# A change to a kernel

A Trainium2 kernel in Tile for eight cores. Each change is traced through the code before it is run; then its result is given, and at the end why.

## The inputs

From the reference program:

~~~python
D_MODEL = 1024
BATCH = 1
SEQ = 1024
DEPTH = 1
CHUNK = 64
D_MIX = 2 * D_MODEL
SSD_WIDTH = D_MIX // 2
SSD_HEAD_DIM = 64
SSD_HEADS = SSD_WIDTH // SSD_HEAD_DIM
SSD_GROUPS = 2
SSD_STATE = 128
SSD_HEADS_PER_GROUP = SSD_HEADS // SSD_GROUPS
CONV_WIDTH = 4
CONV_DIM = SSD_WIDTH + 2 * SSD_GROUPS * SSD_STATE
ATT_WIDTH = D_MIX - SSD_WIDTH
ATT_HEAD_DIM = 64
ATT_HEADS = ATT_WIDTH // (2 * ATT_HEAD_DIM)
ROT_DIM = ATT_HEAD_DIM // 4
ROPE_THETA = 500000.0
Q_BLOCK = 128
IN_DIM = SSD_WIDTH + CONV_DIM + SSD_HEADS + 3 * ATT_WIDTH
SPLITS = (SSD_WIDTH,
          SSD_WIDTH + CONV_DIM,
          SSD_WIDTH + CONV_DIM + SSD_HEADS,
          SSD_WIDTH + CONV_DIM + SSD_HEADS + ATT_WIDTH,
          SSD_WIDTH + CONV_DIM + SSD_HEADS + 2 * ATT_WIDTH)
D_FF = -(-8 * D_MODEL // (3 * 256)) * 256
EPS = 1e-6
kernel_name = "hybrid_ssd_diffattn_swiglu_layer"
_drawn_inputs = setup_float32
def setup_float32(seed: int = 0) -> dict:
    key = jax.random.key(0)
    ks = jax.random.split(key, 24)
    f32 = jnp.float32
    nrm = lambda k, shape, sc: jax.random.normal(k, shape, f32) * sc
    x = jax.random.normal(ks[0], (BATCH, SEQ, D_MODEL), f32)
    dt0 = jnp.exp(jax.random.uniform(ks[6], (DEPTH, SSD_HEADS), f32, math.log(1e-3), math.log(1e-1)))
    dt_bias = dt0 + jnp.log(-jnp.expm1(-dt0))
    a_log = jnp.log(jax.random.uniform(ks[7], (DEPTH, SSD_HEADS), f32, 1.0, 16.0))
    return {
        "x": x,
        "norm1_w": 1.0 + nrm(ks[1], (DEPTH, D_MODEL), 0.02),
        "w_in": nrm(ks[2], (DEPTH, D_MODEL, IN_DIM), D_MODEL ** -0.5),
        "conv_w": nrm(ks[3], (DEPTH, CONV_WIDTH, CONV_DIM), CONV_WIDTH ** -0.5),
        "conv_b": nrm(ks[4], (DEPTH, CONV_DIM), 0.02),
        "dt_bias": dt_bias,
        "a_log": a_log,
        "d_skip": 1.0 + nrm(ks[8], (DEPTH, SSD_HEADS), 0.1),
        "ssd_norm_w": 1.0 + nrm(ks[9], (DEPTH, SSD_WIDTH), 0.02),
        "q_norm_w": 1.0 + nrm(ks[10], (DEPTH, ATT_HEAD_DIM), 0.02),
        "k_norm_w": 1.0 + nrm(ks[11], (DEPTH, ATT_HEAD_DIM), 0.02),
        "lambda_q1": nrm(ks[12], (DEPTH, ATT_HEAD_DIM), 0.1),
        "lambda_k1": nrm(ks[13], (DEPTH, ATT_HEAD_DIM), 0.1),
        "lambda_q2": nrm(ks[14], (DEPTH, ATT_HEAD_DIM), 0.1),
        "lambda_k2": nrm(ks[15], (DEPTH, ATT_HEAD_DIM), 0.1),
        "subln_w": 1.0 + nrm(ks[16], (DEPTH, 2 * ATT_HEAD_DIM), 0.02),
        "w_out": nrm(ks[17], (DEPTH, D_MIX, D_MODEL), D_MIX ** -0.5),
        "norm2_w": 1.0 + nrm(ks[18], (DEPTH, D_MODEL), 0.02),
        "w_gate": nrm(ks[19], (DEPTH, D_MODEL, D_FF), D_MODEL ** -0.5),
        "w_up": nrm(ks[20], (DEPTH, D_MODEL, D_FF), D_MODEL ** -0.5),
        "w_down": nrm(ks[21], (DEPTH, D_FF, D_MODEL), D_FF ** -0.5),
    }
def setup_float32(seed=0):
    import zlib
    import numpy as np
    out = dict(_drawn_inputs(seed))
    spreads = {}
    factors = {'conv_b': 3.532,
     'ssd_norm_w': 4.993,
     'q_norm_w': 5.624,
     'k_norm_w': 6.006,
     'lambda_q2': 8.0,
     'subln_w': 6.074,
     'norm2_w': 5.006}
    for name, (base, spread) in spreads.items():
        noise = np.random.default_rng([zlib.crc32(name.encode()), seed]).standard_normal(out[name].shape)
        drawn = base * np.exp(spread * noise) if base else spread * noise
        out[name] = __import__('jax').numpy.asarray(drawn.astype(out[name].dtype))
    for name, factor in factors.items():
        out[name] = (out[name] * factor).astype(out[name].dtype)
    return out
def setup_inputs():
    return {k: jnp.asarray(v).astype(jnp.bfloat16) for k, v in setup_float32(0).items()}
~~~

## The kernel

This version passes the check below. Parts that the changes do not touch are left out, as marked.

~~~python
import math
from contextlib import ExitStack
import ml_dtypes
import numpy as np
import concourse.bass as bass
import concourse.tile as tile
from concourse import mybir
BF = mybir.dt.bfloat16
FR = mybir.dt.float32r
F32 = mybir.dt.float32
A = mybir.AluOpType
AF = mybir.ActivationFunctionType
AX = mybir.AxisListType
D = 1024
S = 1024
DFF = 2816
EPS = 1e-6
LAMBDA_INIT = 0.8 - 0.6 * math.exp(-0.3 * 0)
NEG = -30000.0
GROUPS = [list(range(8))]
def input_shard_spec():
    return {}
def _const_tables():
    t = np.arange(128)
    ident = np.eye(128, dtype=np.float32)
    triu = (t[:, None] <= t[None, :]).astype(np.float32)
    negm = np.where(t[:, None] > t[None, :], NEG, 0.0).astype(np.float32)
    ones = np.ones((128, 128), np.float32)
    arow = np.zeros((128, 128), np.float32)
    arow[0, :64] = 1.0
    brow = np.zeros((128, 128), np.float32)
    brow[0, 64:] = NEG
    cb = np.concatenate([ident, triu, negm, ones, arow, brow], axis=1).astype(ml_dtypes.bfloat16)
    pos = (np.arange(8)[None, :] * 128 + t[:, None]).astype(np.float32)
    inv = (500000.0 ** (-np.arange(0, 16, 2, dtype=np.float32) / 16.0)).astype(np.float32)
    ang = (pos[:, :, None] * inv[None, None, :]).astype(np.float32)
    cf = np.concatenate([np.cos(ang).reshape(128, 64), np.sin(ang).reshape(128, 64)], axis=1).astype(np.float32)
    return np.ascontiguousarray(cb), np.ascontiguousarray(cf)
def kernel(tc, ins, outs):
    nc = tc.nc
    ins = {k: v[tuple(slice(None) for _ in v.shape)] for k, v in ins.items()}
    V, G, SC, PE, SP = nc.vector, nc.gpsimd, nc.scalar, nc.tensor, nc.sync
    ctx = ExitStack()
    with ctx:
        stat = ctx.enter_context(tc.tile_pool(name="stat", bufs=1))
        arena = ctx.enter_context(tc.tile_pool(name="arena", bufs=1))
        big = ctx.enter_context(tc.tile_pool(name="psbig", bufs=2, space=bass.MemoryType.PSUM))
        pj = ctx.enter_context(tc.tile_pool(name="pspj", bufs=2, space=bass.MemoryType.PSUM))
        sm = ctx.enter_context(tc.tile_pool(name="pssm", bufs=2, space=bass.MemoryType.PSUM))
        def esize(dt):
            return 2 if dt == BF else 4
        class Zone:
            def __init__(self, lo, hi):
                self.cur, self.hi = lo, hi
            def __call__(self, name, shape, dt):
                n = (int(np.prod(shape[1:])) * esize(dt) + 31) // 32 * 32
                off = self.cur
                self.cur += n
                assert self.cur <= self.hi, (name, self.cur, self.hi)
                return arena.tile(shape, dt, name=name, offset=off)
        WB = 8 * DFF * 2
        z1, z2, z3 = Zone(0, WB), Zone(WB, 2 * WB), Zone(2 * WB, 3 * WB)
        Z4 = 3 * WB
        z4 = Zone(Z4, Z4 + 33024)
        def st(name, shape, dt):
            return stat.tile(shape, dt, name=name)
        def ps_sm(shape, dt):
            return sm.tile(shape, dt, name="sm", tag="sm")
        def ps_pj(shape, dt):
            return pj.tile(shape, dt, name="pj", tag="pj")
        def ps_big(shape=(128, 1024), dt=F32):
            return big.tile(list(shape), dt, name="big", tag="big")
        def order(after, before):
            tc.add_manual_dep(after.ins, before.ins.name,
                              mybir.DependencyInfo(mybir.DependencyClass.NoSync, mybir.DependencyReason.DATA), reason="act tables")
        cb_np, cf_np = _const_tables()
        cb_d = nc.inline_tensor(cb_np, name="cb_tab")
        cf_d = nc.inline_tensor(cf_np, name="cf_tab")
        fl_np = np.ones((8, 4), np.float32)
        fl_np[0] = 0.0
        fl_d = nc.inline_tensor(fl_np, name="fl_tab")
        id_d = nc.inline_tensor(np.eye(128, dtype=np.float32), name="id_tab")
        wo = st("wo", [128, 16, 1024], BF)
        yr = st("yr", [128, 16, 128], BF)
        cb = st("cb", [128, 768], BF)
        ident, triu, negm, ones = (cb[:, i * 128:(i + 1) * 128] for i in range(4))
        arow, brow = cb[0:1, 512:640], cb[0:1, 640 + 64:768]
        rows = st("rows", [42, 128], BF)
        vec = st("vec", [128, 42], F32)
        xin = st("xin", [128, 1024], BF)
        idf = st("idf", [128, 128], F32)
        eps = st("eps", [128, 4], F32)
        flag = st("flag", [3, 1], F32)
        mhalf = st("mhalf", [128, 8], F32)
        xraw = z1("xraw", [128, 8, 1024], BF)
        wst = z1("wst", [128, 8, 5 * 128], BF)
        wbc = z1("wbc", [128, 8, 528], BF)
        wch = {m: z1("w" + m, [128, 8, 128], FR) for m in "xz"}
        rowsN = z1("rowsN", [8, 128], BF)
        rowsQ = z1("rowsQ", [3, 128], BF)
        xT = z2("xT", [128, 8, 1024], FR)
        wq = z2("wq", [128, 8, 384], FR)
        bcr = z4("bcr", [128, 8, 260], BF)
        zr = z4("zr", [128, 1024], BF)
        xs = z4("xs", [128, 1024], BF)
        gT = z4("gT", [128, 1024], BF)
        off_e = z4.cur
        hown = z4("hown", [128, 1024], BF)
        halo = z4("halo", [3, 1024], BF)
        xTo = z4("xTo", [128, 8, 132], BF)
        rbc = z1("rbc", [128, 4, 132], BF)
        cbc = z4("cbc", [128, 4, 128], BF)
        sbc = z4("sbc", [128, 4, 128], BF)
        bcs = z4("bcs", [128, 8, 260], BF)
        off_f = z4.cur
        rb = z4("rb", [128, 1024], F32)
        rawx = z4("rawx", [128, 1032], BF)
        ct = [z4("ct%d" % i, [128, 1024], BF) for i in range(2)]
        psp = SP.partition_id()
        wv = ins["w_in"][0].rearrange("(k p) c -> p k c", p=128)
        xv = ins["x"][0].rearrange("(t p) d -> p t d", p=128)
        slot = {m: i for i, m in enumerate("qkvxz")}
        offs = {"z": psp * 128, "x": psp * 128 + 1024, "q": psp * 128 + 2576, "k": psp * 128 + 3600, "v": psp * 128 + 4624}
        def ws(m):
            return wst[:, :, slot[m] * 128:(slot[m] + 1) * 128]
        def wload(m):
            SP.dma_start(out=ws(m), in_=wv[:, :, bass.ds(offs[m], 128)])
        SP.dma_start(out=xin[:], in_=ins["x"][0][bass.ds(psp * 128, 128), :])
        SP.dma_start(out=halo[:], in_=ins["x"][0][bass.ds((psp + 7) % 8 * 128 + 125, 3), :])
        SP.dma_start(out=cb[:, 0:128], in_=cb_d[:, 0:128])
        SP.dma_start(out=rowsN[:], in_=ins["norm1_w"][0].rearrange("(r c) -> r c", c=128))
        SP.dma_start(out=flag[:], in_=fl_d[bass.ds(psp, 1), 0:3].rearrange("a b -> b a"))
        for h in range(2):
            SP.dma_start(out=wbc[:, 4 * h:4 * h + 4, :], in_=wv[:, 4 * h:4 * h + 4, 2048:2576])
        for t in range(4):
            SP.dma_start(out=xraw[:, t, :], in_=xv[:, t, :])
        wload("x")
        for t in range(4, 8):
            SP.dma_start(out=xraw[:, t, :], in_=xv[:, t, :])
        wload("z")
        for m in "qkv":
            wload(m)
        SP.dma_start(out=cb[:, 128:768], in_=cb_d[:, 128:768])
        cf = z3("cf", [128, 2, 8, 8], F32)
        wrope = z3("wrope", [128, 2, 16], BF)
        lamv = z3("lamv", [128, 4, 64], BF)
        hv = st("hv", [128, 16], BF)
        ha = st("ha", [128, 2], BF)
        for j in range(4):
            SC.dma_start(out=rows[17 + 4 * j:21 + 4 * j, :], in_=ins["conv_w"][0][j:j + 1, 1024:1536].rearrange("a (b c) -> (a b) c", b=4))
        SC.dma_start(out=rows[33:37, :], in_=ins["conv_b"][:, 1024:1536].rearrange("a (b c) -> (a b) c", b=4))
        SC.dma_start(out=hv[:], in_=ins["dt_bias"].to_broadcast([128, 16]))
        pg = G.partition_id()
        G.dma_start(out=rows[37:41, :], in_=ins["conv_w"][0][:, bass.ds(pg * 128, 128)])
        G.dma_start(out=rows[41:42, :], in_=ins["conv_b"][:, bass.ds(pg * 128, 128)])
        G.dma_start(out=rows[16:17, :].rearrange("a (b c) -> a b c", b=2),
                    in_=ins["d_skip"][:, bass.ds(pg * 2, 2)].unsqueeze(2).to_broadcast([1, 2, 64]))
        G.dma_start(out=rows[0:8, :], in_=ins["norm2_w"][0].rearrange("(r c) -> r c", c=128))
        G.dma_start(out=rows[8:16, :], in_=ins["ssd_norm_w"][0].rearrange("(r c) -> r c", c=128))
        G.dma_start(out=ha[:], in_=ins["a_log"][:, bass.ds(pg * 2, 2)].to_broadcast([128, 2]))
        G.dma_start(out=wrope[:, 0, :], in_=ins["q_norm_w"][:, 0:16].to_broadcast([128, 16]))
        G.dma_start(out=wrope[:, 1, :], in_=ins["k_norm_w"][:, 0:16].to_broadcast([128, 16]))
        G.dma_start(out=cf[:].rearrange("p a b c -> p (a b c)"), in_=cf_d[:, :])
        G.dma_start(out=idf[:], in_=id_d[:, :])
        G.dma_start(out=rowsQ[0:1, :].rearrange("a (b c) -> a b c", b=2), in_=ins["q_norm_w"].unsqueeze(1).to_broadcast([1, 2, 64]))
        G.dma_start(out=rowsQ[1:2, :].rearrange("a (b c) -> a b c", b=2), in_=ins["k_norm_w"].unsqueeze(1).to_broadcast([1, 2, 64]))
        G.dma_start(out=rowsQ[2:3, :], in_=ins["subln_w"])
        for i, n in enumerate(("lambda_q1", "lambda_k1", "lambda_q2", "lambda_k2")):
            G.dma_start(out=lamv[:, i, :], in_=ins[n].to_broadcast([128, 64]))
# ... lines 170 to 172 left out
        pre = [SC.preload_act_table_set(tab6)]
        def act6(out, in_, func, **kw):
            i = SC.activation(out, in_, func, **kw)
            order(i, pre[-1])
            last6[0] = i
            return i
        last6 = [None]
        def rstd(out_ap, ss_ap, scale):
            act6(out_ap, ss_ap, AF.Ln, scale=scale, bias=eps[0:out_ap.shape[0], 0:1])
            act6(out_ap, out_ap, AF.Exp, scale=-0.5)
        sqx = z3("sqx", [128, 1024], BF)
        ssx = st("ssx", [128, 8], F32)
        rs = st("rs", [128, 8], F32)
        n1ps = ps_sm([128, 8], BF)
        PE.transpose(n1ps[:], rowsN[:], ident[0:8, 0:8])
        n1 = st("n1", [128, 8], F32)
        V.tensor_copy(n1[:], n1ps[:])
        sso = st("sso", [128, 2], F32)
        rso = st("rso", [128, 2], F32)
        V.memset(sso[:], 1.0)
        SC.activation(sqx[:], xin[:], AF.Square, accum_out=sso[:, 0:1])
        SC.activation(sqx[0:3, :], halo[:], AF.Square, accum_out=sso[0:3, 1:2])
        rstd(rso[:], sso[:], 1.0 / D)
# ... lines 196 to 205 left out
        for blk in range(4):
# ... lines 207 to 225 left out
        V.tensor_copy(bcs[:, :, 256:258], dt8)
        V.tensor_tensor(bcs[:, :, 258:260], dt8, bcs[:, :, 256:258], A.subtract)
        vps = ps_sm([128, 42], BF)
        PE.transpose(vps[:], rows[:], ident[0:42, 0:42])
        V.tensor_copy(vec[:], vps[:])
        for blk in range(4):
            V.tensor_scalar(cbc[:, blk, :], rbc[:, blk, 3:131], vec[:, 17 + 12 + blk:17 + 13 + blk], vec[:, 33 + blk:34 + blk], A.mult, A.add)
            for j in range(1, 4):
                c_ = 17 + (3 - j) * 4 + blk
                V.scalar_tensor_tensor(cbc[:, blk, :], rbc[:, blk, 3 - j:131 - j], vec[:, c_:c_ + 1], cbc[:, blk, :], A.mult, A.add)
        silus = [SC.activation(sbc[:], cbc[:], AF.Silu)]
        order(silus[0], last6[0])
        for g in range(2):
            V.tensor_copy(bcs[:, 4 * g:4 * g + 4, 0:256].rearrange("p s (t c) -> p s t c", t=2),
                          sbc[:, g::2, :].unsqueeze(1).to_broadcast([128, 4, 2, 128]))
        with tc.collective(replica_groups=GROUPS, shared_outs=[bcr[:]], sems=1) as cc:
            inc = cc.remote_dma_broadcast_einops(bcr[:], bcs[:], remote_sem=cc.sems[0], rearrange="R p S c -> S p R c")
            cc.wait_inc(cc.sems[0], inc, acquire=[bcr[:]])
        def xtile(t):
            SC.activation(sqx[:], xraw[:, t, :], AF.Square, accum_out=ssx[:, t:t + 1])
            ps = (ps_sm if t % 2 else ps_pj)([128, 8, 128], BF)
            for k in range(8):
                PE.transpose(ps[:, k, :], xraw[:, t, k * 128:(k + 1) * 128], ident)
            V.tensor_tensor(xT[:, :, t * 128:(t + 1) * 128], ps[:], n1[:].unsqueeze(2).to_broadcast([128, 8, 128]), A.mult)
        off_qk = z3.cur
        qk = z3("qk", [128, 8, 256], F32)
        v = z3("v", [128, 8, 128], BF)
        qT = z3("qT", [128, 1024], FR)
        kT = z3("kT", [128, 1024], FR)
        sq = z3("sq", [128, 2, 256], F32)
        ab = z3("ab", [128, 2, 2, 64], F32)
        ssq = st("ssq", [128, 8, 4], F32)
        rq = st("rq", [128, 8, 4], F32)
        tcos = z3("tcos", [128, 8, 2, 16], F32)
        tsin = z3("tsin", [128, 8, 2, 16], F32)
        qkv_w = st("qkvw", [128, 2], F32)
        subv = st("subv", [128, 1], F32)
        def tables():
            qps = ps_sm([128, 4], BF)
            PE.transpose(qps[:, 0:3], rowsQ[:], ident[0:3, 0:3])
            tc.keep_in_program_order(V.tensor_copy(qkv_w[:], qps[:, 0:2]))
            V.tensor_scalar(subv[:], qps[:, 2:3], 1.0 - LAMBDA_INIT, None, A.mult)
            V.memset(qkv_w[0:16, :], 1.0)
            V.memset(qkv_w[64:80, :], 1.0)
            V.tensor_scalar(qkv_w[:, 0:1], qkv_w[:, 0:1], 0.125, None, A.mult)
            for tab, src in ((tcos, cf[:, 0]), (tsin, cf[:, 1])):
                for h in range(2):
                    G.tensor_tensor(tab[:, :, :, h * 8:(h + 1) * 8], src.unsqueeze(2).to_broadcast([128, 8, 2, 8]),
                                    wrope[:, :, h * 8:(h + 1) * 8].unsqueeze(1).to_broadcast([128, 8, 2, 8]), A.mult)
        def qkv_mm(t):
            ps = (ps_sm if t % 2 else ps_pj)([128, 384], F32)
            for k in range(8):
                PE.matmul(ps[:], lhsT=xT[:, k, t * 128:(t + 1) * 128], rhs=wq[:, k, :], start=k == 0, stop=k == 7)
            SC.activation(qk[:, t, :], ps[:, 0:256], AF.Copy, scale=rs[:, t:t + 1])
            SC.activation(v[:, t, :], ps[:, 256:384], AF.Copy, scale=rs[:, t:t + 1])
        def qk_norm(p):
            ts = slice(2 * p, 2 * p + 2)
            q_ = qk[:, ts, :]
            G.tensor_tensor(sq[:], q_, q_, A.mult)
            V.tensor_reduce(ssq[:, ts, :], sq[:].rearrange("p t (g d) -> p t g d", d=64), AX.X, A.add)
            rstd(rq[:, ts, :], ssq[:, ts, :], 1.0 / 64)
            q4 = q_.rearrange("p t (g d) -> p t g d", d=64)
            V.tensor_tensor(q4, q4, rq[:, ts, :].unsqueeze(3).to_broadcast([128, 2, 4, 64]), A.mult)
            rp = q4[:, :, :, 0:16]
            ca = ab[:, 0].rearrange("p t (g d) -> p t g d", d=16)
            sa = ab[:, 1].rearrange("p t (g d) -> p t g d", d=16)
            for gs in range(2):
                g2 = slice(2 * gs, 2 * gs + 2)
                V.tensor_tensor(ca[:, :, g2], rp[:, :, g2], tcos[:, ts, gs, :].unsqueeze(2).to_broadcast([128, 2, 2, 16]), A.mult)
                V.tensor_tensor(sa[:, :, g2], rp[:, :, g2], tsin[:, ts, gs, :].unsqueeze(2).to_broadcast([128, 2, 2, 16]), A.mult)
            V.tensor_tensor(rp[:, :, :, 0:8], ca[:, :, :, 0:8], sa[:, :, :, 8:16], A.subtract)
            V.tensor_tensor(rp[:, :, :, 8:16], ca[:, :, :, 8:16], sa[:, :, :, 0:8], A.add)
        def qk_trans(p):
            pT = ps_sm([128, 2, 256], F32)
            for a in range(2):
                for i in range(2):
                    PE.transpose(pT[:, a, i * 128:(i + 1) * 128], qk[:, 2 * p + i, a * 128:(a + 1) * 128], idf[:])
            sl = slice(p * 256, (p + 1) * 256)
            SC.activation(qT[:, sl], pT[:, 0, :], AF.Copy, scale=qkv_w[:, 0:1])
            V.tensor_scalar(kT[:, sl], pT[:, 1, :], qkv_w[:, 1:2], None, A.mult)
        for t in range(8):
            xtile(t)
            if t % 2:
                pr = slice(t - 1, t + 1)
                G.tensor_scalar(rs[:, pr], ssx[:, pr], 1.0 / D, EPS, A.mult, A.add)
                G.tensor_tensor(rs[:, pr], rs[:, pr], mhalf[:, 0:2], A.pow)
# ... lines 312 to 324 left out
        def load(out, in_):
            i = SP.dma_start(out=out, in_=in_)
            if len(bulk) >= 2:
                tc.add_manual_dep(i.ins, bulk[-2].ins.name,
                                  mybir.DependencyInfo(mybir.DependencyClass.Sync, mybir.DependencyReason.DATA), reason="pace")
            bulk.append(i)
# ... lines 331 to 334 left out
        for k in range(0, 16, 2):
            load(wo[:, k:k + 2, :], wov[:, k:k + 2, :])
        G.memset(rawx[:, 0:8], 0.0)
        for m in "xz":
            for hf in range(2):
                hs = slice(hf * 512, (hf + 1) * 512)
                ps = ps_pj([128, 512], F32)
                for k in range(8):
                    PE.matmul(ps[:], lhsT=wch[m][:, k, :], rhs=xT[:, k, hs], start=k == 0, stop=k == 7)
                dst = zr[:, hs] if m == "z" else rawx[:, 8 + hf * 512:520 + hf * 512]
                V.tensor_tensor(dst, ps[:], rb[:, hs], A.mult)
            if m == "x":
                V.tensor_scalar(ct[1][:], rawx[:, 8:1032], vec[:, 40:41], vec[:, 41:42], A.mult, A.add)
                for j in range(1, 4):
                    V.tensor_scalar(ct[0][:], rawx[:, 8 - j:1032 - j], vec[:, 40 - j:41 - j], None, A.mult)
                    V.tensor_tensor(ct[1][:], ct[1][:], ct[0][:], A.add)
        for d_, s_ in ((xs, ct[1]), (zr, zr)):
            silus.append(SC.activation(d_[:], s_[:], AF.Silu))
            order(silus[-1], silus[-2])
        pre.append(SC.preload_act_table_set(tab6))
        order(pre[-1], silus[-1])
        na = st("na", [128, 2], F32)
        act6(na[:], ha[:], AF.Exp)
# ... lines 358 to 362 left out
        off_p1 = z3.cur + 4096
        Pm = [[z3("P%d%d" % (i, j), [128, 1024], BF) for j in range(2)] for i in range(2)]
        WT = [z3("WT%d" % i, [128, 8, 128], BF) for i in range(2)]
        dg = [[st("dg%d%d" % (i, j), [128, 128], BF) for j in range(2)] for i in range(2)]
        on = z3("on", [128, 8, 128], BF)
        yT = z3("yT", [128, 1024], BF)
        osq = z3("osq", [128, 128], BF)
        am = st("am", [128, 8, 8], F32)
        oss = st("oss", [128, 16], F32)
        def scores(b):
            w = (b + 1) * 128
            P_ = Pm[b % 2]
            if b < 4:
                t_ = ps_big((128, 2, 512))
                sc = [t_[:, 0, :], t_[:, 1, :]]
            else:
                sc = [ps_big()[:] for _ in range(2)]
            for lo in range(0, w, 512):
                hi = min(w, lo + 512)
                for j in range(2):
                    hs = slice(64 * j, 64 * j + 64)
                    PE.matmul(sc[j][:, lo:hi], lhsT=qT[hs, b * 128:(b + 1) * 128], rhs=kT[hs, lo:hi], start=True, stop=hi != w)
            for j in range(2):
                PE.matmul(sc[j][:, w - 64:w], lhsT=arow, rhs=brow, start=False, stop=True)
            if b < 4:
                V.tensor_reduce(am[:, b, 0:2], t_[:, :, 0:w], AX.X, A.max, negate=True)
            for j in range(2):
                if b >= 4:
                    V.tensor_reduce(am[:, b, j:j + 1], sc[j][:, 0:w], AX.X, A.max, negate=True)
                act6(P_[j][:, 0:w], sc[j][:, 0:w], AF.Exp, bias=am[:, b, j:j + 1],
                                            accum_out=am[:, b, 2 + j:3 + j])
            V.reciprocal(am[:, b, 4:6], am[:, b, 2:4])
            G.tensor_scalar(dg[b % 2][0][:], ident, am[:, b, 4:5], None, A.mult)
            G.tensor_scalar(dg[b % 2][1][:], ident, am[:, b, 5:6], nlam[:], A.mult, A.mult)
        def values(b):
            n = b % 2
            for lo in range(0, b + 1, 4):
                hi = min(b + 1, lo + 4)
                wps = ps_sm([128, 4, 128], F32)
                for kb in range(lo, hi):
                    for j in range(2):
                        PE.matmul(wps[:, kb - lo, :], lhsT=Pm[n][j][:, kb * 128:(kb + 1) * 128], rhs=dg[n][j][:],
                                  start=j == 0, stop=j == 1)
                if lo == 0:
                    SC.activation(WT[n][:, lo:hi, :], wps[:, 0:hi - lo, :], AF.Copy)
                else:
                    V.tensor_copy(WT[n][:, lo:hi, :], wps[:, 0:hi - lo, :])
            ops = ps_sm([128, 128], F32)
            for kb in range(b + 1):
                PE.matmul(ops[:], lhsT=WT[n][:, kb, :], rhs=v[:, kb, :], start=kb == 0, stop=kb == b)
            V.tensor_copy(on[:, b, :], ops[:])
            SC.activation(osq[:], on[:, b, :], AF.Square, accum_out=oss[:, b:b + 1])
        def att_out(hf):
            b0 = 4 * hf
            rstd(oss[:, 8 + b0:12 + b0], oss[:, b0:b0 + 4], 1.0 / 128)
            o_ = on[:, b0:b0 + 4, :]
            V.tensor_tensor(o_, o_, oss[:, 8 + b0:12 + b0].unsqueeze(2).to_broadcast([128, 4, 128]), A.mult)
            tps = ps_sm([128, 512], BF)
            for i in range(4):
                PE.transpose(tps[:, i * 128:(i + 1) * 128], on[:, b0 + i, :], ident)
            SC.activation(yT[:, b0 * 128:b0 * 128 + 512], tps[:], AF.Copy, scale=subv[:])
# ... lines 424 to 454 left out
        BT = ov2("BT", [128, 8, 128], BF)
        stb = ov2("stb", [128, 8, 128], BF)
        stf = arena.tile([128, 8, 128], F32, name="stf", offset=off_p1)
        def decay(q):
            dps = ps_pj([128, 4, 128], F32)
            for i in range(4):
                ix = q * 4 + i
# ... lines 462 to 531 left out
        rg = st("rg", [128, 4], F32)
        def wout_ssd():
            SC.activation(ysq[:], yr[:, 0:8, :], AF.Square)
            gss = ps_pj([128, 2], F32)
            for r in range(8):
                g = r // 4
                PE.matmul(gss[:, g:g + 1], lhsT=ysq[:, r, :], rhs=ones[:, 0:1], start=r % 4 == 0, stop=r % 4 == 3)
            V.tensor_tensor(yn[:], yr[:, 0:8, :], vec[:, 8:16].unsqueeze(2).to_broadcast([128, 8, 128]), A.mult)
            rstd(rg[:, 2:4], gss[:], 1.0 / 512)
            for g in range(2):
                for hf in range(2):
                    hs = slice(hf * 512, (hf + 1) * 512)
                    gp = ps_pj([128, 512], F32)
                    for r in range(4 * g, 4 * g + 4):
                        PE.matmul(gp[:], lhsT=yn[:, r, :], rhs=wo[:, r, hs], start=r == 4 * g, stop=r == 4 * g + 3)
                    V.scalar_tensor_tensor(x2[:, hs], gp[:], rg[:, 2 + g:3 + g], xin[:, hs] if g == 0 else x2[:, hs], A.mult, A.add)
        tables()
        V.tensor_copy(wq[:, :, 0:128], ws("q"))
        SC.activation(wq[:, :, 128:256], ws("k"), AF.Copy)
        G.tensor_copy(wq[:, :, 256:384], ws("v"))
        qkv_mm(0)
# ... lines 553 to 564 left out
        qkv_mm(4)
# ... lines 566 to 570 left out
        qkv_mm(6)
# ... lines 572 to 580 left out
        with tc.collective(replica_groups=GROUPS, shared_outs=[yr[:]], sems=2) as cc:
# ... lines 582 to 584 left out
            lp = z3("lp", [128, 2, 64], F32)
            ls = st("ls", [128, 4], F32)
            nlam = st("nlam", [128, 1], F32)
            for i in range(2):
                lp_i = V.scalar_tensor_tensor(lp[:, i, :], lamv[:, 2 * i, :], 1.0, lamv[:, 2 * i + 1, :], A.mult, A.mult,
                                       accum_out=ls[:, i:i + 1])
                tc.keep_in_program_order(lp_i)
            act6(ls[:, 2:4], ls[:, 0:2], AF.Exp)
            V.tensor_scalar(nlam[:], ls[:, 3:4], ls[:, 2:3], -LAMBDA_INIT, A.subtract, A.add)
            scores(0)
            for b in range(1, 8):
                scores(b)
                values(b - 1)
                if b == 4:
                    att_out(0)
                if b == 6:
                    wout_ssd()
            values(7)
            att_out(1)
            inc = cc.remote_dma_broadcast_einops(yr[:, 8:16, :], yT[:].rearrange("p (s c) -> p s c", s=8),
                                                 remote_sem=cc.sems[1], rearrange="R p S c -> S p R c")
            cc.wait_inc(cc.sems[1], inc, acquire=[yr[:, 8:16, :]])
        wg = arena.tile([128, 8, DFF], BF, name="wg", offset=0)
        wu = arena.tile([128, 8, DFF], BF, name="wu", offset=WB)
        wd1 = arena.tile([128, 22, 1024], BF, name="wd1", offset=2 * WB)
# ... lines 610 to 622 left out
        for hf in range(2):
# ... lines 624 to 656 left out
        og = arena.tile([128, 4, 8, 256], BF, name="og", offset=0)
# ... lines 658 to 668 left out
~~~

## The check

Each version is built for the chip and then run in the instruction-level simulator with its race detector on. The run must end, and the outputs must be finite and agree with the reference within bounds. A version can fail by a data race, a semaphore race, a deadlock, NaN or inf, wrong values, a read of memory that it has not written, or a refusal by the build. The simulator fills memory that was never written with NaN and refuses most reads of bytes that still belong to an earlier tile. Tile gives a tile its slot at its first write; tiles of one tag take their slots in the order in which the code first writes them, while other ready work may be reordered; a deadlock over slots is found when the kernel is built. The race detector takes semaphore waits and drains, with what follows from them, as order. Queue order serves between TensorE's matmuls and transposes, except in the row-tile case below; on another engine it does not order a compute instruction's write after an earlier compute instruction's read, whatever the distance. It also counts as data races, when nothing orders them, two engines on one PSUM bank and 32-partition quadrant, reads included; two matmuls from different row tiles of one tiling mode into one bank and quadrant; and two Pool instructions in which different Q7 cores both read or both write the same 16 partitions, the cores being counted from each operand's start partition. A wait on an engine's compute instruction covers its earlier compute instructions. Most reads of SBUF or PSUM bytes last written under another tensor's name are refused, padding included.

## Change 1, to the kernel above

~~~diff
--- before.py
+++ after.py
@@ -84,9 +84,12 @@
         yr = st("yr", [128, 16, 128], BF)
         cb = st("cb", [128, 768], BF)
         ident, triu, negm, ones = (cb[:, i * 128:(i + 1) * 128] for i in range(4))
-        arow, brow = cb[0:1, 512:640], cb[0:1, 640 + 64:768]
-        rows = st("rows", [42, 128], BF)
-        vec = st("vec", [128, 42], F32)
+        arow, brow, brow_all = cb[0:1, 512:640], cb[0:1, 640 + 64:768], cb[0:1, 640:768]
+        rowsB = st("rowsB", [20, 128], BF)
+        rows = st("rows", [22, 128], BF)
+        vec = st("vec", [128, 22], F32)
+        vecB = st("vecB", [128, 20], F32)
+        onesr = st("onesr", [65, 128], FR)
         xin = st("xin", [128, 1024], BF)
         idf = st("idf", [128, 128], F32)
         eps = st("eps", [128, 4], F32)
@@ -109,13 +112,13 @@
         halo = z4("halo", [3, 1024], BF)
         xTo = z4("xTo", [128, 8, 132], BF)
         rbc = z1("rbc", [128, 4, 132], BF)
-        cbc = z4("cbc", [128, 4, 128], BF)
+        z4.cur += 1024
         sbc = z4("sbc", [128, 4, 128], BF)
         bcs = z4("bcs", [128, 8, 260], BF)
         off_f = z4.cur
         rb = z4("rb", [128, 1024], F32)
         rawx = z4("rawx", [128, 1032], BF)
-        ct = [z4("ct%d" % i, [128, 1024], BF) for i in range(2)]
+        z4.cur += 4096
         psp = SP.partition_id()
         wv = ins["w_in"][0].rearrange("(k p) c -> p k c", p=128)
         xv = ins["x"][0].rearrange("(t p) d -> p t d", p=128)
@@ -125,48 +128,49 @@
             return wst[:, :, slot[m] * 128:(slot[m] + 1) * 128]
         def wload(m):
             SP.dma_start(out=ws(m), in_=wv[:, :, bass.ds(offs[m], 128)])
+        cf = z3("cf", [128, 2, 8, 8], F32)
+        wrope = z3("wrope", [128, 2, 16], BF)
+        lamv = z3("lamv", [128, 4, 64], BF)
+        hv = st("hv", [128, 16], BF)
+        ha = st("ha", [128, 2], BF)
         SP.dma_start(out=xin[:], in_=ins["x"][0][bass.ds(psp * 128, 128), :])
+        SP.dma_start(out=cb[:, 0:128], in_=cb_d[:, 0:128])
         SP.dma_start(out=halo[:], in_=ins["x"][0][bass.ds((psp + 7) % 8 * 128 + 125, 3), :])
-        SP.dma_start(out=cb[:, 0:128], in_=cb_d[:, 0:128])
-        SP.dma_start(out=rowsN[:], in_=ins["norm1_w"][0].rearrange("(r c) -> r c", c=128))
-        SP.dma_start(out=flag[:], in_=fl_d[bass.ds(psp, 1), 0:3].rearrange("a b -> b a"))
         for h in range(2):
             SP.dma_start(out=wbc[:, 4 * h:4 * h + 4, :], in_=wv[:, 4 * h:4 * h + 4, 2048:2576])
+        SP.dma_start(out=flag[:], in_=fl_d[bass.ds(psp, 1), 0:3].rearrange("a b -> b a"))
         for t in range(4):
             SP.dma_start(out=xraw[:, t, :], in_=xv[:, t, :])
         wload("x")
         for t in range(4, 8):
             SP.dma_start(out=xraw[:, t, :], in_=xv[:, t, :])
         wload("z")
+        SP.dma_start(out=cb[:, 128:768], in_=cb_d[:, 128:768])
+        SP.dma_start(out=cf[:].rearrange("p a b c -> p (a b c)"), in_=cf_d[:, :])
+        SP.dma_start(out=wrope[:, 0, :], in_=ins["q_norm_w"][:, 0:16].to_broadcast([128, 16]))
+        SP.dma_start(out=wrope[:, 1, :], in_=ins["k_norm_w"][:, 0:16].to_broadcast([128, 16]))
         for m in "qkv":
             wload(m)
-        SP.dma_start(out=cb[:, 128:768], in_=cb_d[:, 128:768])
-        cf = z3("cf", [128, 2, 8, 8], F32)
-        wrope = z3("wrope", [128, 2, 16], BF)
-        lamv = z3("lamv", [128, 4, 64], BF)
-        hv = st("hv", [128, 16], BF)
-        ha = st("ha", [128, 2], BF)
+        SP.dma_start(out=idf[:], in_=id_d[:, :])
+        SP.dma_start(out=rowsQ[0:1, :].rearrange("a (b c) -> a b c", b=2), in_=ins["q_norm_w"].unsqueeze(1).to_broadcast([1, 2, 64]))
+        SP.dma_start(out=rowsQ[1:2, :].rearrange("a (b c) -> a b c", b=2), in_=ins["k_norm_w"].unsqueeze(1).to_broadcast([1, 2, 64]))
+        SP.dma_start(out=rowsQ[2:3, :], in_=ins["subln_w"])
+        SC.dma_start(out=rowsN[:], in_=ins["norm1_w"][0].rearrange("(r c) -> r c", c=128))
         for j in range(4):
-            SC.dma_start(out=rows[17 + 4 * j:21 + 4 * j, :], in_=ins["conv_w"][0][j:j + 1, 1024:1536].rearrange("a (b c) -> (a b) c", b=4))
-        SC.dma_start(out=rows[33:37, :], in_=ins["conv_b"][:, 1024:1536].rearrange("a (b c) -> (a b) c", b=4))
-        SC.dma_start(out=hv[:], in_=ins["dt_bias"].to_broadcast([128, 16]))
+            SC.dma_start(out=rowsB[4 * j:4 * j + 4, :], in_=ins["conv_w"][0][j:j + 1, 1024:1536].rearrange("a (b c) -> (a b) c", b=4))
+        SC.dma_start(out=rowsB[16:20, :], in_=ins["conv_b"][:, 1024:1536].rearrange("a (b c) -> (a b) c", b=4))
         pg = G.partition_id()
-        G.dma_start(out=rows[37:41, :], in_=ins["conv_w"][0][:, bass.ds(pg * 128, 128)])
-        G.dma_start(out=rows[41:42, :], in_=ins["conv_b"][:, bass.ds(pg * 128, 128)])
+        G.dma_start(out=hv[:], in_=ins["dt_bias"].to_broadcast([128, 16]))
+        G.dma_start(out=rows[17:21, :], in_=ins["conv_w"][0][:, bass.ds(pg * 128, 128)])
+        G.dma_start(out=rows[21:22, :], in_=ins["conv_b"][:, bass.ds(pg * 128, 128)])
         G.dma_start(out=rows[16:17, :].rearrange("a (b c) -> a b c", b=2),
                     in_=ins["d_skip"][:, bass.ds(pg * 2, 2)].unsqueeze(2).to_broadcast([1, 2, 64]))
         G.dma_start(out=rows[0:8, :], in_=ins["norm2_w"][0].rearrange("(r c) -> r c", c=128))
         G.dma_start(out=rows[8:16, :], in_=ins["ssd_norm_w"][0].rearrange("(r c) -> r c", c=128))
         G.dma_start(out=ha[:], in_=ins["a_log"][:, bass.ds(pg * 2, 2)].to_broadcast([128, 2]))
-        G.dma_start(out=wrope[:, 0, :], in_=ins["q_norm_w"][:, 0:16].to_broadcast([128, 16]))
-        G.dma_start(out=wrope[:, 1, :], in_=ins["k_norm_w"][:, 0:16].to_broadcast([128, 16]))
-        G.dma_start(out=cf[:].rearrange("p a b c -> p (a b c)"), in_=cf_d[:, :])
-        G.dma_start(out=idf[:], in_=id_d[:, :])
-        G.dma_start(out=rowsQ[0:1, :].rearrange("a (b c) -> a b c", b=2), in_=ins["q_norm_w"].unsqueeze(1).to_broadcast([1, 2, 64]))
-        G.dma_start(out=rowsQ[1:2, :].rearrange("a (b c) -> a b c", b=2), in_=ins["k_norm_w"].unsqueeze(1).to_broadcast([1, 2, 64]))
-        G.dma_start(out=rowsQ[2:3, :], in_=ins["subln_w"])
-        for i, n in enumerate(("lambda_q1", "lambda_k1", "lambda_q2", "lambda_k2")):
-            G.dma_start(out=lamv[:, i, :], in_=ins[n].to_broadcast([128, 64]))
+        def lambda_loads():
+            for i, n in enumerate(("lambda_q1", "lambda_k1", "lambda_q2", "lambda_k2")):
+                G.dma_start(out=lamv[:, i, :], in_=ins[n].to_broadcast([128, 64]))
         V.memset(eps[:], EPS)
         V.memset(mhalf[:], -0.5)
         tab6 = "natural_log_exp_and_others"
@@ -180,13 +184,23 @@
         def rstd(out_ap, ss_ap, scale):
             act6(out_ap, ss_ap, AF.Ln, scale=scale, bias=eps[0:out_ap.shape[0], 0:1])
             act6(out_ap, out_ap, AF.Exp, scale=-0.5)
+        off_sqx = z3.cur
         sqx = z3("sqx", [128, 1024], BF)
+        z3.cur += 2048
+        off_pt0 = z3.cur
+        dgb = z3("dgb", [128, 16, 128], BF)
+        dgx = z3("dgx", [128, 4, 128], BF)
         ssx = st("ssx", [128, 8], F32)
         rs = st("rs", [128, 8], F32)
         n1ps = ps_sm([128, 8], BF)
         PE.transpose(n1ps[:], rowsN[:], ident[0:8, 0:8])
         n1 = st("n1", [128, 8], F32)
         V.tensor_copy(n1[:], n1ps[:])
+        vbp = ps_sm([128, 20], BF)
+        PE.transpose(vbp[:], rowsB[:], ident[0:20, 0:20])
+        V.tensor_copy(vecB[:], vbp[:])
+        for i in range(16):
+            V.tensor_scalar(dgb[:, i, :], ident, vecB[:, i:i + 1], None, A.mult)
         sso = st("sso", [128, 2], F32)
         rso = st("rso", [128, 2], F32)
         V.memset(sso[:], 1.0)
@@ -225,16 +239,17 @@
         dt8 = dte[:].rearrange("p (s h) -> p s h", h=2)
         V.tensor_copy(bcs[:, :, 256:258], dt8)
         V.tensor_tensor(bcs[:, :, 258:260], dt8, bcs[:, :, 256:258], A.subtract)
-        vps = ps_sm([128, 42], BF)
-        PE.transpose(vps[:], rows[:], ident[0:42, 0:42])
-        V.tensor_copy(vec[:], vps[:])
+        cvp = ps_sm([128, 4, 128], F32)
         for blk in range(4):
-            V.tensor_scalar(cbc[:, blk, :], rbc[:, blk, 3:131], vec[:, 17 + 12 + blk:17 + 13 + blk], vec[:, 33 + blk:34 + blk], A.mult, A.add)
-            for j in range(1, 4):
-                c_ = 17 + (3 - j) * 4 + blk
-                V.scalar_tensor_tensor(cbc[:, blk, :], rbc[:, blk, 3 - j:131 - j], vec[:, c_:c_ + 1], cbc[:, blk, :], A.mult, A.add)
-        silus = [SC.activation(sbc[:], cbc[:], AF.Silu)]
-        order(silus[0], last6[0])
+            for j in range(4):
+                PE.matmul(cvp[:, blk, :], lhsT=dgb[:, 4 * j + blk, :], rhs=rbc[:, blk, j:j + 128], start=j == 0, stop=j == 3)
+        silus = []
+        def silu(out, in_, **kw):
+            i = SC.activation(out, in_, AF.Silu, **kw)
+            order(i, silus[-1] if silus else last6[0])
+            silus.append(i)
+        for blk in range(4):
+            silu(sbc[:, blk, :], cvp[:, blk, :], bias=vecB[:, 16 + blk:17 + blk])
         for g in range(2):
             V.tensor_copy(bcs[:, 4 * g:4 * g + 4, 0:256].rearrange("p s (t c) -> p s t c", t=2),
                           sbc[:, g::2, :].unsqueeze(1).to_broadcast([128, 4, 2, 128]))
@@ -247,17 +262,18 @@
             for k in range(8):
                 PE.transpose(ps[:, k, :], xraw[:, t, k * 128:(k + 1) * 128], ident)
             V.tensor_tensor(xT[:, :, t * 128:(t + 1) * 128], ps[:], n1[:].unsqueeze(2).to_broadcast([128, 8, 128]), A.mult)
-        off_qk = z3.cur
+        off_pt1 = z3.cur
         qk = z3("qk", [128, 8, 256], F32)
-        v = z3("v", [128, 8, 128], BF)
+        sq = z3("sq", [128, 2, 256], F32)
+        ab = z3("ab", [128, 2, 2, 64], F32)
+        tcos = z3("tcos", [128, 8, 2, 16], F32)
+        tsin = z3("tsin", [128, 8, 2, 16], F32)
+        assert z3.cur - off_pt1 == 13312
+        v = z3("v", [128, 8, 130], BF)
         qT = z3("qT", [128, 1024], FR)
         kT = z3("kT", [128, 1024], FR)
-        sq = z3("sq", [128, 2, 256], F32)
-        ab = z3("ab", [128, 2, 2, 64], F32)
         ssq = st("ssq", [128, 8, 4], F32)
         rq = st("rq", [128, 8, 4], F32)
-        tcos = z3("tcos", [128, 8, 2, 16], F32)
-        tsin = z3("tsin", [128, 8, 2, 16], F32)
         qkv_w = st("qkvw", [128, 2], F32)
         subv = st("subv", [128, 1], F32)
         def tables():
@@ -277,7 +293,7 @@
             for k in range(8):
                 PE.matmul(ps[:], lhsT=xT[:, k, t * 128:(t + 1) * 128], rhs=wq[:, k, :], start=k == 0, stop=k == 7)
             SC.activation(qk[:, t, :], ps[:, 0:256], AF.Copy, scale=rs[:, t:t + 1])
-            SC.activation(v[:, t, :], ps[:, 256:384], AF.Copy, scale=rs[:, t:t + 1])
+            SC.activation(v[:, t, 0:128], ps[:, 256:384], AF.Copy, scale=rs[:, t:t + 1])
         def qk_norm(p):
             ts = slice(2 * p, 2 * p + 2)
             q_ = qk[:, ts, :]
@@ -335,6 +351,11 @@
         for k in range(0, 16, 2):
             load(wo[:, k:k + 2, :], wov[:, k:k + 2, :])
         G.memset(rawx[:, 0:8], 0.0)
+        vps = ps_sm([128, 22], BF)
+        PE.transpose(vps[:], rows[:], ident[0:22, 0:22])
+        V.tensor_copy(vec[:], vps[:])
+        for j in range(4):
+            G.tensor_scalar(dgx[:, j, :], ident, vec[:, 17 + j:18 + j], None, A.mult)
         for m in "xz":
             for hf in range(2):
                 hs = slice(hf * 512, (hf + 1) * 512)
@@ -343,14 +364,12 @@
                     PE.matmul(ps[:], lhsT=wch[m][:, k, :], rhs=xT[:, k, hs], start=k == 0, stop=k == 7)
                 dst = zr[:, hs] if m == "z" else rawx[:, 8 + hf * 512:520 + hf * 512]
                 V.tensor_tensor(dst, ps[:], rb[:, hs], A.mult)
-            if m == "x":
-                V.tensor_scalar(ct[1][:], rawx[:, 8:1032], vec[:, 40:41], vec[:, 41:42], A.mult, A.add)
-                for j in range(1, 4):
-                    V.tensor_scalar(ct[0][:], rawx[:, 8 - j:1032 - j], vec[:, 40 - j:41 - j], None, A.mult)
-                    V.tensor_tensor(ct[1][:], ct[1][:], ct[0][:], A.add)
-        for d_, s_ in ((xs, ct[1]), (zr, zr)):
-            silus.append(SC.activation(d_[:], s_[:], AF.Silu))
-            order(silus[-1], silus[-2])
+                if m == "x":
+                    cvx = ps_sm([128, 512], F32)
+                    for j in range(4):
+                        PE.matmul(cvx[:], lhsT=dgx[:, j, :], rhs=rawx[:, 5 + j + hf * 512:517 + j + hf * 512], start=j == 0, stop=j == 3)
+                    silu(xs[:, hs], cvx[:], bias=vec[:, 21:22])
+        silu(zr[:], zr[:])
         pre.append(SC.preload_act_table_set(tab6))
         order(pre[-1], silus[-1])
         na = st("na", [128, 2], F32)
@@ -360,18 +379,29 @@
         dt = dtt[:]
         adt = st("adt", [128, 8, 2], F32)
         Bs, Cs = bcr[:, :, 0:128], bcr[:, :, 128:256]
-        off_p1 = z3.cur + 4096
-        Pm = [[z3("P%d%d" % (i, j), [128, 1024], BF) for j in range(2)] for i in range(2)]
-        WT = [z3("WT%d" % i, [128, 8, 128], BF) for i in range(2)]
-        dg = [[st("dg%d%d" % (i, j), [128, 128], BF) for j in range(2)] for i in range(2)]
         on = z3("on", [128, 8, 128], BF)
         yT = z3("yT", [128, 1024], BF)
-        osq = z3("osq", [128, 128], BF)
-        am = st("am", [128, 8, 8], F32)
+        nm = z3("nm", [128, 8, 66], F32)
+        mrow = z3("mrow", [65, 1024], FR)
+        osq = st("osq", [128, 128], BF)
+        o1 = st("o1", [128, 128], F32)
+        rec = st("rec", [128, 8, 2], F32)
         oss = st("oss", [128, 16], F32)
-        def scores(b):
+        pt = [arena.tile([128, 2560], BF, name="pt0", offset=off_pt0), arena.tile([128, 6656], BF, name="pt1", offset=off_pt1)]
+        ptv = {}
+        for h in range(2):
+            o_ = 0
+            for kb in range(4 * h + 4):
+                w = 512 * (h + 1) - max(kb * 128, h * 512)
+                ptv[h, kb] = pt[h][:, o_:o_ + 2 * w].rearrange("p (j w) -> p j w", j=2)
+                o_ += 2 * w
+        G.memset(nm[:], 0.0)
+        G.memset(v[:, :, 128:130], 1.0)
+        onf = st("onf", [65, 128], F32)
+        G.memset(onf[:], 1.0)
+        V.tensor_copy(onesr[:], onf[:])
+        def maxes(b):
             w = (b + 1) * 128
-            P_ = Pm[b % 2]
             if b < 4:
                 t_ = ps_big((128, 2, 512))
                 sc = [t_[:, 0, :], t_[:, 1, :]]
@@ -385,32 +415,39 @@
             for j in range(2):
                 PE.matmul(sc[j][:, w - 64:w], lhsT=arow, rhs=brow, start=False, stop=True)
             if b < 4:
-                V.tensor_reduce(am[:, b, 0:2], t_[:, :, 0:w], AX.X, A.max, negate=True)
+                V.tensor_reduce(nm[:, b, 0:65:64], t_[:, :, 0:w], AX.X, A.max, negate=True)
+            else:
+                for j in range(2):
+                    V.tensor_reduce(nm[:, b, 64 * j:64 * j + 1], sc[j][:, 0:w], AX.X, A.max, negate=True)
+        def max_rows(h):
+            ps = ps_sm([65, 4, 128], F32)
+            for i in range(4):
+                PE.transpose(ps[:, i, :], nm[:, 4 * h + i, 0:65], idf[:])
+            SC.activation(mrow[:, h * 512:(h + 1) * 512], ps[:].rearrange("p b q -> p (b q)"), AF.Copy)
+        def probs(h, kb):
+            qlo = max(kb * 128, h * 512)
+            w = 512 * (h + 1) - qlo
+            ps = ps_big((128, 2, 512))
             for j in range(2):
-                if b >= 4:
-                    V.tensor_reduce(am[:, b, j:j + 1], sc[j][:, 0:w], AX.X, A.max, negate=True)
-                act6(P_[j][:, 0:w], sc[j][:, 0:w], AF.Exp, bias=am[:, b, j:j + 1],
-                                            accum_out=am[:, b, 2 + j:3 + j])
-            V.reciprocal(am[:, b, 4:6], am[:, b, 2:4])
-            G.tensor_scalar(dg[b % 2][0][:], ident, am[:, b, 4:5], None, A.mult)
-            G.tensor_scalar(dg[b % 2][1][:], ident, am[:, b, 5:6], nlam[:], A.mult, A.mult)
+                hs = slice(64 * j, 64 * j + 64)
+                PE.matmul(ps[:, j, 0:w], lhsT=kT[hs, kb * 128:(kb + 1) * 128], rhs=qT[hs, qlo:qlo + w], start=True, stop=False)
+            diag = qlo == kb * 128
+            for j in range(2):
+                PE.matmul(ps[:, j, 0:w], lhsT=onesr[64 * j:64 * j + 1, :], rhs=mrow[64 * j:64 * j + 1, qlo:qlo + w], start=False, stop=not diag)
+            if diag:
+                for j in range(2):
+                    PE.matmul(ps[:, j, 0:64], lhsT=brow_all, rhs=arow[:, 0:64], start=False, stop=True)
+            act6(ptv[h, kb], ps[:, :, 0:w], AF.Exp)
         def values(b):
-            n = b % 2
-            for lo in range(0, b + 1, 4):
-                hi = min(b + 1, lo + 4)
-                wps = ps_sm([128, 4, 128], F32)
-                for kb in range(lo, hi):
-                    for j in range(2):
-                        PE.matmul(wps[:, kb - lo, :], lhsT=Pm[n][j][:, kb * 128:(kb + 1) * 128], rhs=dg[n][j][:],
-                                  start=j == 0, stop=j == 1)
-                if lo == 0:
-                    SC.activation(WT[n][:, lo:hi, :], wps[:, 0:hi - lo, :], AF.Copy)
-                else:
-                    V.tensor_copy(WT[n][:, lo:hi, :], wps[:, 0:hi - lo, :])
-            ops = ps_sm([128, 128], F32)
-            for kb in range(b + 1):
-                PE.matmul(ops[:], lhsT=WT[n][:, kb, :], rhs=v[:, kb, :], start=kb == 0, stop=kb == b)
-            V.tensor_copy(on[:, b, :], ops[:])
+            h = b // 4
+            ops = ps_sm([128, 2, 130], F32)
+            for j in range(2):
+                for kb in range(b + 1):
+                    q0 = b * 128 - max(kb * 128, h * 512)
+                    PE.matmul(ops[:, j, 0:129], lhsT=ptv[h, kb][:, j, q0:q0 + 128], rhs=v[:, kb, 0:129], start=kb == 0, stop=kb == b)
+            V.reciprocal(rec[:, b, :], ops[:, :, 128])
+            V.tensor_scalar(o1[:], ops[:, 1, 0:128], rec[:, b, 1:2], nlam[:], A.mult, A.mult)
+            V.scalar_tensor_tensor(on[:, b, :], ops[:, 0, 0:128], rec[:, b, 0:1], o1[:], A.mult, A.add)
             SC.activation(osq[:], on[:, b, :], AF.Square, accum_out=oss[:, b:b + 1])
         def att_out(hf):
             b0 = 4 * hf
@@ -454,7 +491,7 @@
         xdt2 = ov2("xdt2", [128, 8, 128], BF)
         BT = ov2("BT", [128, 8, 128], BF)
         stb = ov2("stb", [128, 8, 128], BF)
-        stf = arena.tile([128, 8, 128], F32, name="stf", offset=off_p1)
+        stf = arena.tile([128, 8, 128], F32, name="stf", offset=off_sqx)
         def decay(q):
             dps = ps_pj([128, 4, 128], F32)
             for i in range(4):
@@ -546,6 +583,7 @@
                         PE.matmul(gp[:], lhsT=yn[:, r, :], rhs=wo[:, r, hs], start=r == 4 * g, stop=r == 4 * g + 3)
                     V.scalar_tensor_tensor(x2[:, hs], gp[:], rg[:, 2 + g:3 + g], xin[:, hs] if g == 0 else x2[:, hs], A.mult, A.add)
         tables()
+        lambda_loads()
         V.tensor_copy(wq[:, :, 0:128], ws("q"))
         SC.activation(wq[:, :, 128:256], ws("k"), AF.Copy)
         G.tensor_copy(wq[:, :, 256:384], ws("v"))
@@ -562,12 +600,17 @@
         ssd_seq()
         qk_norm(1)
         qk_trans(0)
+        for b in range(2):
+            maxes(b)
         qkv_mm(4)
         qkv_mm(5)
         ssd_states(0)
         ssd_m(0)
         qk_norm(2)
         qk_trans(1)
+        for b in range(2, 4):
+            maxes(b)
+        max_rows(0)
         qkv_mm(6)
         qkv_mm(7)
         ssd_states(1)
@@ -578,28 +621,32 @@
         qk_norm(3)
         qk_trans(2)
         qk_trans(3)
+        lp = z3("lp", [128, 2, 64], F32)
+        ls = st("ls", [128, 4], F32)
+        nlam = st("nlam", [128, 1], F32)
+        for i in range(2):
+            lp_i = V.scalar_tensor_tensor(lp[:, i, :], lamv[:, 2 * i, :], 1.0, lamv[:, 2 * i + 1, :], A.mult, A.mult,
+                                   accum_out=ls[:, i:i + 1])
+            tc.keep_in_program_order(lp_i)
+        act6(ls[:, 2:4], ls[:, 0:2], AF.Exp)
+        V.tensor_scalar(nlam[:], ls[:, 3:4], ls[:, 2:3], -LAMBDA_INIT, A.subtract, A.add)
+        for kb in range(4):
+            probs(0, kb)
         with tc.collective(replica_groups=GROUPS, shared_outs=[yr[:]], sems=2) as cc:
             inc = cc.remote_dma_broadcast_einops(yr[:, 0:8, :], gT[:].rearrange("p (s c) -> p s c", s=8),
                                                  remote_sem=cc.sems[0], rearrange="R p S c -> S p R c")
             cc.wait_inc(cc.sems[0], inc, acquire=[yr[:, 0:8, :]])
-            lp = z3("lp", [128, 2, 64], F32)
-            ls = st("ls", [128, 4], F32)
-            nlam = st("nlam", [128, 1], F32)
-            for i in range(2):
-                lp_i = V.scalar_tensor_tensor(lp[:, i, :], lamv[:, 2 * i, :], 1.0, lamv[:, 2 * i + 1, :], A.mult, A.mult,
-                                       accum_out=ls[:, i:i + 1])
-                tc.keep_in_program_order(lp_i)
-            act6(ls[:, 2:4], ls[:, 0:2], AF.Exp)
-            V.tensor_scalar(nlam[:], ls[:, 3:4], ls[:, 2:3], -LAMBDA_INIT, A.subtract, A.add)
-            scores(0)
-            for b in range(1, 8):
-                scores(b)
-                values(b - 1)
-                if b == 4:
-                    att_out(0)
-                if b == 6:
-                    wout_ssd()
-            values(7)
+            wout_ssd()
+            for b in range(4, 8):
+                maxes(b)
+            max_rows(1)
+            for b in range(4):
+                values(b)
+            att_out(0)
+            for kb in range(8):
+                probs(1, kb)
+            for b in range(4, 8):
+                values(b)
             att_out(1)
             inc = cc.remote_dma_broadcast_einops(yr[:, 8:16, :], yT[:].rearrange("p (s c) -> p s c", s=8),
                                                  remote_sem=cc.sems[1], rearrange="R p S c -> S p R c")
~~~

### Trace

1. Hunks in order.
- Constants: `brow_all` is added; `rows` and `vec` are split into `rowsB`/`vecB` (20) and `rows`/`vec` (22); `onesr` is new.
- z4: `cbc` and `ct` go, their bytes are kept by `z4.cur +=`.
- Loads: reordered across SP, ACT and Pool; `lambda_loads()` comes later.
- z3: a gap after `sqx`, then `dgb`, `dgx`, `off_pt0`.
- Convolutions: both move to TensorE, into `cvp` and `cvx` of tag `sm`.
- z3 order: `qk, sq, ab, tcos, tsin` become 13312 bytes at `off_pt1`; `v` widens to 130.
- Attention: `scores` becomes `maxes`, `max_rows`, `probs`; `values` uses transposed probabilities and a ones column.
- `stf` moves to `off_sqx`; the schedule at the end is rearranged.

2. Indices of the B/C convolution. `rowsB[4*j:4*j+4]` holds tap j. The old code paired `rbc[3:131]` with row 17+12+blk, tap 3. The new one pairs `rbc[:, blk, j:j+128]` with `dgb[:, 4*j+blk]`; j=0, 1 and 3 all agree. Bias is `vecB[:, 16+blk]`. `cvp` is 4×128 fp32, 2048 bytes, one bank; the four groups run one after another in disjoint columns, so a later `start` clears bits only of finished groups.

3. The x convolution: `rawx[5+j+hf*512 : 517+j+hf*512]`. For hf=0, j=0 this is 5:517, with 5..7 zeroed by the memset. For hf=1, j=3 it is 520:1032. Old tap 3 read from 8, which matches. `vec` rows 17..20 and 21 match the new loads, and `vec` is written just before `dgx` reads it.

4. Does z3 fit? cf 512, wrope 64, lamv 512, sqx 2048, gap 2048, dgb 4096, dgx 1024 give 10304. The block of 13312 gives 23616. v 2080 gives 25696, qT and kT 33888, on and yT 37984, nm 2112 gives 40096, mrow 44192, lp 512 gives 44704, against 45056. This fits on the printed lines. For `stat`, arena at most 168192 plus wo 32768, yr 4096, cb 1536, xin 2048, idf 512, rows and rowsB 512, onesr, o1 and onf 1536, osq 256 gives at most 211456, plus the small tiles; the Trainium skill gives about 208 KiB (212992) usable. Left-out lines hold other tiles, so the total cannot be formed. It remains a risk.

5. Overlaid tiles. `pt0` is 2560 bf16 = 5120 bytes, exactly dgb plus dgx. For h=0 the widths are 512, 384, 256, 128, doubled: 2560. For h=1: five of 1024, then 768, 512, 256: 6656, the exact size of `pt1`. dgb and dgx are last read in the convolutions, before `probs(0, 0)`. qk, sq, ab, tcos and tsin are last read by `qk_norm(3)`/`qk_trans(3)`, before `probs(1, 0)`. Does `values` read unwritten bytes? For b=5, kb=0, q0=640-512=128, and 128:256 lies in w=512. For b=7, kb=7, q0=0. Each slice was written by `act6(ptv[h, kb], ...)`.

6. New reads. `nm` is memset whole, then columns 0 and 64 are replaced; `max_rows` reads 0:65 and writes 65 partitions of `mrow`. `v[:, :, 128:130]` is memset to 1.0 and the matmul reads 0:129. `onesr` is written from `onf`. `nlam` is written before the first `values`. Nothing printed reads first.

7. Mask and sums. The old matmul gives queries below 64 and keys from 64 the value NEG. Transposed, `lhsT=brow_all` (keys) with `rhs=arow[:, 0:64]` (queries) adds the same. `ops` column 128 is the row sum, and `rec` scales it as `dg` did. The two j groups of `ops` run one after the other in disjoint columns of one bank. Each VectorE instruction has a single PSUM tensor input.

8. TensorE writes in `probs`. `ps` is (128, 2, 512) fp32, so j=0 is one bank and j=1 the next. First trip h=0, kb=0, qlo=0, w=512, diag true. Issue order:
- kT[0:64] to bank 0, and kT[64:128] to bank 1, K=64.
- `onesr[0:1]` with `mrow[0:1]` to bank 0, K=1 at partition 0.
- `onesr[64:65]` with `mrow[64:65]` to bank 1, K=1 at partition 64.
- `brow_all` with `arow[:, 0:64]` to bank 0, then to bank 1, K=1 at partition 0.

Question: do two row tiles of one mode meet in one bank? The Trainium skill says the row of a tile position follows from where `lhsT` and `rhs` start in SBUF, at 0/32/64/96. A one-row operand is a 32-row tile. So bank 1 receives a write from row tile 64 (`onesr[64:65]`) and then from row tile 0 (`brow_all`), both 32-row by 128-column, over all four quadrants and even the same columns 0:64.

9. Is anything ordering that pair? Both are TensorE instructions in one queue. Queue order does not serve across row tiles of one tiling mode that write one bank and quadrant. Their inputs `mrow`, `onesr` and `cb` are ready long before, so no wait of another engine falls between them; the only instruction between is `brow_all` into bank 0, whose target slot is already held. `ps` is one tile, and the accumulation `start=False` makes both add to the same words. The Trainium skill warns, for PSUM, that different row tiles cannot access one bank at once and that software must keep them apart.

10. Was that pair present before? In the old `scores` and in `maxes`, the j=1 bank takes a 64-row tile at partition 64 and then a 32-row one at 0: tiles of two different modes. The new pair differs in that both are 32-row. One doubt: the 64-row kT product and the 32-row onesr product are of different modes, so they are not counted; float32r is only said to force the column group, and nothing says it widens the row group.

11. Middle and last trips: h=1, kb=0 has qlo=512, diag false, so no mask matmul and no conflict. h=1, kb=4 to 7 are diagonal and repeat it. In total 8 of the 12 `probs` calls meet it, the first being the very first call.

12. Slots and semaphores. `big` is written in code order by `maxes` and `probs`, each released by its VectorE or ACT readers; `sm` tiles are each drained by a reader before two further tiles. No new explicit semaphore appears, and the `sems=2` exchange is kept. decay, ssd_cum, ssd_m, ssd_out, ssd_seq, ssd_states and ssd_y are partly left out and not judged.

13. Weighing: algebra, indices, overlays and first writes close on printed lines. The stat total is a possible build refusal that cannot be settled. The row-tile pair in bank 1 of `probs(0, 0)` is present on every schedule, with no wait between. The forecast is a data race of the PSUM kind between `onesr[64:65]` and `brow_all`.

Verdict before the run: it fails with a data race (chance of passing: 21 in 100).

### Result

The version failed with a data race.

~~~text
concourse.bass_interp.WorkerRaceCondition: Worker process crashed during simulation: 1 (exit code 1), 2 (exit code 1), 3 (exit code 1), 4 (exit code 1), 5 (exit code 1), 6 (exit code 1), 7 (exit code 1), 8 (exit code 1)
Worker 1 raised bass_rust.PsumBankConflict: PSUM bank conflict (core 0): PE WRITE(big_974) and the earlier PE WRITE(big_974) both use PSUM bank 3, partitions 0-31, and nothing orders them: the earlier instruction is PE instruction #636 and engine PE is only synchronized with PE instructions through #628. PSUM collision: two Tensor Engine matmuls from different row tiles (stationary operands at SBUF partitions 64 and 0, tiling mode 32x128) write the same PSUM bank quadrant (partitions 0-127 and 0-127) without ordering. The PE array runs different row tiles of one tiling mode concurrently; on tr [cut]
Prior Instruction I-978 :  PE Matmult out=[dt.float32@big_974_set+512:[[1024, 128], [1, 512]]] in=[dt.float32r@mrow_547_set+65536:[[1024, 1], [1, 512]], dt.float32r@onesr_116_set+8192:[[128, 1], [1, 128]]] start_tensor_calc=False stop_tensor_calc=False tile_size=(32, 128) tile_position=(64, 0)  layer=timed_kernel
Current Instruction I-980 :  PE Matmult out=[dt.float32@big_974_set+512:[[1024, 128], [1, 64]]] in=[dt.bfloat16@cb_111_set+512:[[768, 1], [1, 64]], dt.bfloat16@cb_111_set+640:[[768, 1], [1, 128]]] start_tensor_calc=False stop_tensor_calc=True tile_size=(32, 128) tile_position=(0, 0) ldweights=False  update:S[PE_88]+=13 layer=timed_kernel
Prior Instruction Traceback:
File "kernel.py", line 634, in kernel
probs(0, kb)
File "kernel.py", line 436, in probs
PE.matmul(ps[:, j, 0:w], lhsT=onesr[64 * j:64 * j + 1, :], rhs=mrow[64 * j:64 * j + 1, qlo:qlo + w], start=False, stop=not diag)
~~~

## Why change 1 failed

Another version passed the same check. Against the failing version (the hunks that bear on the fault; 8 others are left out):

~~~diff
--- before.py
+++ after.py
@@ -27,9 +27,9 @@
     negm = np.where(t[:, None] > t[None, :], NEG, 0.0).astype(np.float32)
     ones = np.ones((128, 128), np.float32)
     arow = np.zeros((128, 128), np.float32)
-    arow[0, :64] = 1.0
+    arow[0, :64] = arow[64, :64] = 1.0
     brow = np.zeros((128, 128), np.float32)
-    brow[0, 64:] = NEG
+    brow[0, 64:] = brow[64, 64:] = NEG
     cb = np.concatenate([ident, triu, negm, ones, arow, brow], axis=1).astype(ml_dtypes.bfloat16)
     pos = (np.arange(8)[None, :] * 128 + t[:, None]).astype(np.float32)
     inv = (500000.0 ** (-np.arange(0, 16, 2, dtype=np.float32) / 16.0)).astype(np.float32)
@@ -84,7 +84,9 @@
         yr = st("yr", [128, 16, 128], BF)
         cb = st("cb", [128, 768], BF)
         ident, triu, negm, ones = (cb[:, i * 128:(i + 1) * 128] for i in range(4))
-        arow, brow, brow_all = cb[0:1, 512:640], cb[0:1, 640 + 64:768], cb[0:1, 640:768]
+        arow = [cb[64 * j:64 * j + 1, 512:640] for j in range(2)]
+        brow_all = [cb[64 * j:64 * j + 1, 640:768] for j in range(2)]
+        brow = [b_[:, 64:128] for b_ in brow_all]
         rowsB = st("rowsB", [20, 128], BF)
         rows = st("rows", [22, 128], BF)
         vec = st("vec", [128, 22], F32)
@@ -413,7 +418,7 @@
                     hs = slice(64 * j, 64 * j + 64)
                     PE.matmul(sc[j][:, lo:hi], lhsT=qT[hs, b * 128:(b + 1) * 128], rhs=kT[hs, lo:hi], start=True, stop=hi != w)
             for j in range(2):
-                PE.matmul(sc[j][:, w - 64:w], lhsT=arow, rhs=brow, start=False, stop=True)
+                PE.matmul(sc[j][:, w - 64:w], lhsT=arow[j], rhs=brow[j], start=False, stop=True)
             if b < 4:
                 V.tensor_reduce(nm[:, b, 0:65:64], t_[:, :, 0:w], AX.X, A.max, negate=True)
             else:
@@ -436,7 +441,7 @@
                 PE.matmul(ps[:, j, 0:w], lhsT=onesr[64 * j:64 * j + 1, :], rhs=mrow[64 * j:64 * j + 1, qlo:qlo + w], start=False, stop=not diag)
             if diag:
                 for j in range(2):
-                    PE.matmul(ps[:, j, 0:64], lhsT=brow_all, rhs=arow[:, 0:64], start=False, stop=True)
+                    PE.matmul(ps[:, j, 0:64], lhsT=brow_all[j], rhs=arow[j][:, 0:64], start=False, stop=True)
             act6(ptv[h, kb], ps[:, :, 0:w], AF.Exp)
         def values(b):
             h = b // 4
~~~

The message names the pair: `onesr[64 * j:64 * j + 1, :]` with `mrow` for j=1 (I-978), then `lhsT=brow_all, rhs=arow[:, 0:64]` (I-980). Both write `big_974` at offset 512, the j=1 half, bank 3 in the message. `mrow` is read from element 65536 = 64·1024 over 512 columns, so qlo=0 and w=512: the first call, `probs(0, 0)`.

The rule comes from the check, the message and the PSUM skill page: queue order does not order TensorE writes from different row tiles of one tiling mode into one bank and quadrant. One-row operands run as 32x128 tiles, here at partitions 64 and 0. PE #636 is the earlier instruction, and PE is synchronized only through #628.

In the first kernel, `scores` also follows a partition-64 tile with `arow`/`brow` at partition 0, in the j=1 bank. There the first tile has 64 rows, so the two are of different modes.

The repair cures it. Row 64 of both tables is filled, and `brow_all[j]` with `arow[j]` starts at partition 64 for j=1, so both writes use one row tile and queue order serves. `maxes` takes `arow[j]` and `brow[j]`, which start at the same partitions.

The hazard is not the simulator's alone: the PSUM page measured error 1004 for such writes at four or more fp32 columns per matmul, and these two write 512 and 64 columns. This kernel on a chip: not run.

The trace in hindsight. The forecast was right. Steps 8 and 9 decided it: "row tile 64 (`onesr[64:65]`) and then from row tile 0 (`brow_all`)", with only the bank-0 `brow_all` between, which fits I-978 and I-980. Step 10's doubt about modes is settled for the 32-row pair: the message prints tile_size=(32, 128) for both. Step 4's stat total is settled too, since the build reached simulation. Step 11's count holds: four diagonal calls for h=0 and four for h=1, out of 12. No step that bears on the fault is false; only step 1 lists `off_pt0` after `dgx`, while the code sets it before `dgb`, as step 5 uses it. The forecast did not rest on left-out lines; steps 4 and 12 set those aside.

To carry over. When a rank-one mask or bias matmul is added to a PSUM accumulation, compare its operands' start partition and row-tile size with every other matmul into that bank. Two 32-row tiles of one tiling mode at partitions 64 and 0 that write one bank and quadrant are not ordered by the TensorE queue.
